# A change to a kernel

A Trainium2 kernel in Tile for eight cores. Each change is traced through the code before it is run; then its result is given, and at the end why.

## The inputs

From the reference program:

~~~python
D_MODEL = 2048
BATCH = 1
SEQ = 256
DEPTH = 2
RET_HEAD_DIM = 256
RET_HEADS = (D_MODEL // 2) // RET_HEAD_DIM
RET_WIDTH = RET_HEADS * RET_HEAD_DIM
RET_CHUNK = 128
POOL_WINDOWS = (2, 4, 8, 16)
POOL_WIDTH = D_MODEL - RET_WIDTH
POOL_GROUP = POOL_WIDTH // len(POOL_WINDOWS)
EVEN_IN = 4 * RET_WIDTH + POOL_WIDTH
ATTN_HEAD_DIM = 64
ATTN_Q_HEADS = D_MODEL // ATTN_HEAD_DIM
ATTN_KV_HEADS = ATTN_Q_HEADS // 8
ATTN_GROUP = ATTN_Q_HEADS // ATTN_KV_HEADS
ATTN_Q_WIDTH = ATTN_Q_HEADS * ATTN_HEAD_DIM
ATTN_KV_WIDTH = ATTN_KV_HEADS * ATTN_HEAD_DIM
ODD_IN = ATTN_Q_WIDTH + 2 * ATTN_KV_WIDTH
WINDOW = 128
ATTN_BLOCK = 128
D_FF = 5632
CONV_WIDTH = 3
N_EVEN = (DEPTH + 1) // 2
N_ODD = DEPTH // 2
DEEPNORM_ALPHA = (2 * DEPTH) ** 0.25
DEEPNORM_BETA = (8 * DEPTH) ** -0.25
LN_EPS = 1e-5
kernel_name = 'hybrid_retention_pool_swa_sink_convffn'
_drawn_inputs = setup_float32
def setup_float32(seed: int = 0) -> dict:
    key = jax.random.key(0)
    ks = jax.random.split(key, 16)
    def nrm(k, shape, scale):
        return jax.random.normal(k, shape, jnp.float32) * scale
    return {
        'x': nrm(ks[0], (BATCH, SEQ, D_MODEL), 1.0),
        'ln_gain': 1.0 + nrm(ks[1], (DEPTH, 2, D_MODEL), 0.02),
        'ln_bias': nrm(ks[2], (DEPTH, 2, D_MODEL), 0.02),
        'even_w_in': nrm(ks[3], (N_EVEN, D_MODEL, EVEN_IN), D_MODEL ** -0.5),
        'pool_w': nrm(ks[4], (N_EVEN, len(POOL_WINDOWS), POOL_GROUP, POOL_GROUP), POOL_GROUP ** -0.5),
        'pool_scale': 1.0 + nrm(ks[5], (N_EVEN, POOL_WIDTH), 0.1),
        'even_w_out': nrm(ks[6], (N_EVEN, D_MODEL, D_MODEL), DEEPNORM_BETA * D_MODEL ** -0.5),
        'attn_w_qkv': nrm(ks[7], (N_ODD, D_MODEL, ODD_IN), D_MODEL ** -0.5),
        'attn_b_qkv': nrm(ks[8], (N_ODD, ODD_IN), 0.02),
        'attn_sinks': nrm(ks[9], (N_ODD, ATTN_Q_HEADS), 0.5),
        'attn_w_out': nrm(ks[10], (N_ODD, ATTN_Q_WIDTH, D_MODEL), DEEPNORM_BETA * ATTN_Q_WIDTH ** -0.5),
        'ffn_w_in': nrm(ks[11], (DEPTH, D_MODEL, 2 * D_FF), D_MODEL ** -0.5),
        'ffn_conv_w': nrm(ks[12], (DEPTH, CONV_WIDTH, 2 * D_FF), CONV_WIDTH ** -0.5),
        'ffn_conv_b': nrm(ks[13], (DEPTH, 2 * D_FF), 0.02),
        'ffn_w_out': nrm(ks[14], (DEPTH, D_FF, D_MODEL), DEEPNORM_BETA * D_FF ** -0.5),
    }
def setup_float32(seed=0):
    import zlib
    import numpy as np
    out = dict(_drawn_inputs(seed))
    spreads = {}
    factors = {'attn_b_qkv': 8.0, 'attn_sinks': 5.103, 'ffn_conv_b': 6.075}
    for name, (base, spread) in spreads.items():
        noise = np.random.default_rng([zlib.crc32(name.encode()), seed]).standard_normal(out[name].shape)
        drawn = base * np.exp(spread * noise) if base else spread * noise
        out[name] = jnp.asarray(drawn.astype(out[name].dtype))
    for name, factor in factors.items():
        out[name] = (out[name] * factor).astype(out[name].dtype)
    return out
def setup_inputs():
    return {k: jnp.asarray(v).astype(jnp.bfloat16) for k, v in setup_float32(0).items()}
~~~

## The kernel

This version passes the check below.

~~~python
import math
import numpy as np
import ml_dtypes
import concourse.bass as bass
from concourse import mybir
from concourse.libnrt import (
    TRN2_NUM_CORES_PER_NODE,
    PhysicalAddress,
    get_dma_mask_from_physical,
    logical_to_physical_core_id,
)
from concourse.kernels.custom_comms.operand import DstId, remote_transfer
BF = mybir.dt.bfloat16
F32 = mybir.dt.float32
ALU = mybir.AluOpType
AF = mybir.ActivationFunctionType
AX = mybir.AxisListType
D = 2048
S = 256
KB = D // 128
ALPHA = float((2 * 2) ** 0.25)
EPS = 1e-5
FF = 5632
FC = FF // 8
NCH = 2
N = S // NCH
NG = N + 2
IN_FLIGHT = 1100 * 1024
ALLC = ("core_a", "core_b", "hbm")
PAIR = ("core_a", "core_b")
def input_shard_spec():
    return {
        "ln_gain": (None, None, ALLC),
        "ln_bias": (None, None, ALLC),
        "even_w_in": (None, "hbm", None),
        "pool_w": (None, PAIR, None, "hbm"),
        "pool_scale": (None, ALLC),
        "attn_sinks": (None, ALLC),
        "attn_w_out": (None, ALLC, None),
        "ffn_w_out": (None, ALLC, None),
    }
def _tables():
    j = np.arange(128)[:, None].astype(np.float64)
    i = np.arange(128)[None, :].astype(np.float64)
    dec = np.zeros((4, 128, 256))
    pool = np.zeros((4, 128, 384))
    for h in range(4):
        lg = math.log1p(-(2.0 ** (-5.0 - h)))
        sc = 256.0 ** -0.5
        dec[h, :, :128] = np.where(i >= j, np.exp(lg * np.maximum(i - j, 0)), 0.0) * sc
        dec[h, :, 128:] = np.exp(lg * (128 + i - j)) * sc
        w = (2, 4, 8, 16)[h]
        t = np.arange(256)[None, :]
        s = np.arange(256)[:, None]
        p = ((s <= t) & (s > t - w)) / np.minimum(t + 1, w) - (s == t)
        pool[h, :, :256] = p[:128]
        pool[h, :, 256:] = p[128:, 128:]
    slopes = (2.0 ** (-8.0 / 32)) ** np.arange(1, 33)
    slo = np.broadcast_to(slopes.reshape(8, 1, 4), (8, 128, 4)).astype(np.float32)
    hi = slo.astype(ml_dtypes.bfloat16).astype(np.float32)
    slo = np.concatenate([hi, slo - hi], axis=2)
    qi = np.arange(128)[:, None]
    kj = np.arange(256)[None, :]
    delta = 128 + qi - kj
    nd = np.where((delta >= 0) & (delta < 128), -delta, -1e30)
    return (
        dec.astype(np.float32),
        pool.astype(ml_dtypes.bfloat16),
        np.ascontiguousarray(slo).astype(np.float32),
        nd.astype(ml_dtypes.bfloat16),
        np.eye(128).astype(ml_dtypes.bfloat16),
    )
def _pair_plan():
    plans = []
    for slot in (0, 1):
        phys = [logical_to_physical_core_id(lg, slot, trn_type="TRN2") for lg in range(TRN2_NUM_CORES_PER_NODE)]
        to = {}
        for lg, ps in enumerate(phys):
            pd = phys[lg ^ 1]
            to[ps] = (pd, get_dma_mask_from_physical(ps, pd))
        plans.append(to)
    return plans
def kernel(tc, ins, outs):
    nc = tc.nc
    out = outs[0]
    G = [list(range(8))]
    dec_np, pool_np, slo_np, nd_np, id_np = _tables()
    dec_d = nc.inline_tensor(dec_np, name="dec_t")
    pool_d = nc.inline_tensor(pool_np, name="pool_t")
    slo_d = nc.inline_tensor(slo_np, name="slo_t")
    nd_d = nc.inline_tensor(nd_np, name="nd_t")
    id_d = nc.inline_tensor(id_np, name="id_t")
    ET = mybir.EngineType
    with (
        tc.sbuf_pool(name="const", bufs=1) as cp,
        tc.sbuf_pool(name="win", bufs=4) as wip,
        tc.sbuf_pool(name="win1", bufs=2) as wip1,
        tc.sbuf_pool(name="win2", bufs=2) as wip2,
        tc.sbuf_pool(name="wout", bufs=8) as wop,
        tc.sbuf_pool(name="act", bufs=1) as ap_,
        tc.sbuf_pool(name="tmp", bufs=2) as tp,
        tc.sbuf_pool(name="tmp1", bufs=1) as tp1,
        tc.sbuf_pool(name="tmp3", bufs=3) as tp3,
        tc.psum_pool(name="ps", bufs=5) as pp,
        tc.psum_pool(name="ps2", bufs=2) as pp2,
        tc.psum_pool(name="ps3", bufs=1) as pp3,
    ):
        flight = []
        def wait_for(d, name, reason):
            tc.add_manual_dep(d.ins, name,
                              mybir.DependencyInfo(mybir.DependencyClass.Sync, mybir.DependencyReason.DATA), reason=reason)
        def ld(out, in_, limit=IN_FLIGHT):
            d = nc.sync.dma_start(out=out, in_=in_)
            size = 2 * math.prod(out.shape)
            left = limit - size
            for prev, n in reversed(flight):
                if left < n:
                    wait_for(d, prev, "few loads in flight")
                    break
                left -= n
            flight.append((d.ins.name, size))
            return d
        queue = []
        def later(out, in_):
            queue.append((out, in_))
        def pump(size=None, after=None, limit=IN_FLIGHT):
            while queue and (size is None or size > 0):
                o, i = queue.pop(0)
                d = ld(o, i, limit)
                if after is not None:
                    wait_for(d, after.ins.name, "behind an exchange")
                    after = None
                if size is not None:
                    size -= 2 * math.prod(o.shape)
        ident = cp.tile([128, 128], BF, name="ident")
        ld(out=ident[:], in_=id_d[:, :])
        pid = nc.sync.partition_id()
        pair = pid // 2
        half = pid % 2
        krows = lambda a: a.rearrange("(k p) c -> p k c", p=128)
        xin_t = wop.tile([128, D], BF, name="wout")
        xin = [xin_t[:, c * 1024:(c + 1) * 1024] for c in range(NCH)]
        for c in range(NCH):
            ld(out=xin[c], in_=ins["x"][0, c * N:(c + 1) * N, bass.ds(half * 1024, 1024)])
        ewin = ins["even_w_in"]
        win0 = []
        for g, ks in enumerate(((0, 2, 4), (4, 8))):
            t = wip1.tile([128, 8192], BF, name="win1") if g == 0 else wip2.tile([128, 7168], BF, name="win2")
            tv = t[:, 0:5120].rearrange("p (k c) -> p k c", k=4)
            for k, e in zip(ks, ks[1:]):
                rows = slice(k * 128, e * 128)
                for b in range(5):
                    ld(out=tv[:, k - 4 * g:e - 4 * g, b * 256:(b + 1) * 256],
                       in_=krows(ewin[0, rows, bass.ds(b * 1024 + pair * 256, 256)]))
            win0 += [tv[:, k, :] for k in range(4)]
        dec = cp.tile([128, 256], F32, name="dec")
        ld(out=dec[:], in_=dec_d[bass.ds(pair, 1), :, :].rearrange("o p f -> (o p) f"))
        pmat = cp.tile([128, 384], BF, name="pmat")
        ld(out=pmat[:], in_=pool_d[bass.ds(pair, 1), :, :].rearrange("o p f -> (o p) f"))
        pw = cp.tile([128, 2, 128], BF, name="pw")
        ld(out=pw[:], in_=krows(ins["pool_w"][0, 0, :, :]))
        psc_b = cp.tile([128, 1], BF, name="psc_b")
        ld(out=psc_b[:], in_=ins["pool_scale"][0, :].rearrange("(p b) -> p b", b=1))
        ewo = ins["even_w_out"]
        wout0 = []
        for k in range(2):
            t = wop.tile([128, D], BF, name="wout")
            later(out=t[:], in_=ewo[0, bass.ds(k * 1024 + pid * 128, 128), :])
            wout0.append(t[:])
        snd_t = ap_.tile([128, NCH, 8, 2 * N], BF, name="snd")
        snd = [snd_t[:, c] for c in range(NCH)]
        PW = 1280
        snd_f = snd_t[:].rearrange("p c r f -> p (c r f)")
        psnd = snd_f[:, 0:2 * PW].rearrange("p (c f) -> p c f", c=2)
        xo_in = snd_f[:, 2 * PW:2 * PW + NCH * 256].rearrange("p (c f) -> p c f", c=NCH)
        later(out=xo_in, in_=ins["x"][0, :, bass.ds(pid * 256, 256)].rearrange("(c p) f -> p c f", p=N))
        slo = cp.tile([128, 8], F32, name="slo")
        later(out=slo[:], in_=slo_d[bass.ds(pid, 1), :, :].rearrange("o p f -> (o p) f"))
        nd = cp.tile([128, 256], BF, name="nd")
        later(out=nd[:], in_=nd_d[:, :])
        lng_b = cp.tile([128, 2, 4, 2], BF, name="lng_b")
        for gi, nm in enumerate(("ln_gain", "ln_bias")):
            later(out=lng_b[:, gi, :, :], in_=ins[nm][:, :, :].rearrange("l s (b p) -> p (l s) b", p=128))
        def load_conv(l):
            t = cp.tile([8, FC], BF, name=f"cwr{l}")
            for b in range(2):
                later(out=t[b * 4:b * 4 + 3, :], in_=ins["ffn_conv_w"][l, :, bass.ds(b * FF + pid * FC, FC)])
                later(out=t[b * 4 + 3:b * 4 + 4, :], in_=ins["ffn_conv_b"][l:l + 1, bass.ds(b * FF + pid * FC, FC)])
            return t
        def load_ffn_in(l):
            fw = ins["ffn_w_in"]
            cwr = load_conv(l)
            win = []
            for g, (c0, n, kk) in enumerate(((0, 256, 4), (256, 448, 2))):
                if g == 0:
                    ts = [wip.tile([128, 4096], BF, name="win") for b in range(2)]
                else:
                    ts = [wip1.tile([128, 8192], BF, name="win1"), wip2.tile([128, 7168], BF, name="win2")]
                tv = [t[:].rearrange("p (k c) -> p k c", k=KB) for t in ts]
                for b in range(2):
                    for k in range(0, KB, kk):
                        later(out=tv[b][:, k:k + kk, 0:n],
                              in_=krows(fw[l, k * 128:(k + kk) * 128, bass.ds(b * FF + pid * FC + c0, n)]))
                win.append(tv)
            return win, cwr
        def load_ffn_out(l):
            wo = []
            for k in range(6):
                n = 128 if k < 5 else 64
                t = wop.tile([128, D], BF, name="wout")
                for h in range(2):
                    later(out=t[0:n, h * 1024:(h + 1) * 1024],
                       in_=ins["ffn_w_out"][l, k * 128:k * 128 + n, h * 1024:(h + 1) * 1024])
                wo.append(t[:])
            return wo
        ffn0 = load_ffn_in(0)
        wo0 = load_ffn_out(0)
        n_ffn0 = len(queue)
        wq = cp.tile([128, KB, 384], BF, name="wq")
        qw = ins["attn_w_qkv"]
        for k in range(0, KB, 4):
            later(out=wq[:, k:k + 4, 0:256], in_=krows(qw[0, k * 128:(k + 4) * 128, bass.ds(pid * 256, 256)]))
            later(out=wq[:, k:k + 4, 256:320], in_=krows(qw[0, k * 128:(k + 4) * 128, bass.ds(2048 + pair * 64, 64)]))
            later(out=wq[:, k:k + 4, 320:384], in_=krows(qw[0, k * 128:(k + 4) * 128, bass.ds(2304 + pair * 64, 64)]))
        bq = cp.tile([128, 3], BF, name="bq")
        bqi = ins["attn_b_qkv"]
        later(out=bq[:, 0:2], in_=bqi[0, bass.ds(pid * 256, 256)].rearrange("(b p) -> p b", p=128))
        for hh in range(2):
            later(out=bq[hh * 64:hh * 64 + 64, 2:3],
               in_=bqi[0, bass.ds(2048 + hh * 256 + pair * 64, 64)].rearrange("(p i) -> p i", i=1))
        snk_b = cp.tile([128, 4], BF, name="snk_b")
        later(out=snk_b[:], in_=ins["attn_sinks"][0:1, :].broadcast_to((128, 4)))
        wao = []
        for k in range(2):
            t = wop.tile([128, D], BF, name="wout")
            later(out=t[:], in_=ins["attn_w_out"][0, k * 128:(k + 1) * 128, :])
            wao.append(t[:])
        ones = cp.tile([128, 128], BF, name="ones")
        identf = cp.tile([128, 128], F32, name="identf")
        nhalf = cp.tile([128, 1], F32, name="nhalf")
        lng = cp.tile([128, 2, 4, 2], F32, name="lng")
        psc = cp.tile([128, 1], F32, name="psc")
        nsnk = cp.tile([128, 4], F32, name="nsnk")
        diag = cp.tile([128, 8, 128], BF, name="diag")
        bqf = cp.tile([128, 3], F32, name="bqf")
        snk = cp.tile([128, 4], F32, name="snk")
        cwf = cp.tile([128, 4, 11], F32, name="cwf")
        dummy = cp.tile([128, 1], F32, name="dummy")
        rs = [ap_.tile([128, 8, 2 * N], BF, name=f"rs{c}") for c in range(NCH)]
        ag = [ap_.tile([128, 8, 2, NG], BF, name=f"ag{c}") for c in range(NCH)]
        zs = [ap_.tile([128, 2, NG], BF, name=f"zs{c}") for c in range(NCH)]
        RM = [ap_.tile([128, 2, N], F32, name=f"RM{c}") for c in range(NCH)]
        base = [ap_.tile([128, N], BF, name=f"base{c}") for c in range(NCH)]
        corr = ap_.tile([128, 12, N], BF, name="corr")
        halo = ap_.tile([128, 6, 2, 2], BF, name="halo")
        sr = [ap_.tile([128, 8, 2], F32, name=f"sr{c}") for c in range(NCH)]
        prcv = [ap_.tile([128, PW], BF, name=f"prcv{c}") for c in range(NCH)]
        xo = [ap_.tile([128, 2, N], BF, name=f"xo{c}") for c in range(NCH)]
        mm = nc.tensor.matmul
        pst = pp3.tile([128, 512], F32, name="pst")
        def warm(n):
            for _ in range(2 * n):
                mm(pst[:, 384:512], ones[:], ones[:], start=True, stop=True)
        def acc():
            return pp.tile([128, 512], F32, name="acc")
        def table(func):
            nc.scalar.activation(dummy[:], nhalf[:], func)
        with (
            tc.collective(
                replica_groups=G,
                shared_outs=[t[:] for t in rs] + [t[:] for t in ag] + [t[:] for t in sr] + [t[:] for t in prcv],
                sems=4 * NCH * 3 + NCH,
            ) as cc,
            tc.manual_schedule(engines={ET.PE, ET.DVE, ET.Activation, ET.Pool}),
        ):
            sems = list(cc.sems)
            nc.vector.memset(ones[:], 1.0)
            warm(18)
            nc.vector.memset(nhalf[:], -0.5)
            for c in range(NCH):
                nc.gpsimd.memset(base[c][:], 0.0)
            nc.gpsimd.memset(corr[:], 0.0)
            table(AF.Silu)
            nc.gpsimd.tensor_copy(identf[:], ident[:])
            def xk(c, kb):
                return ag[c][:, kb // 2, kb % 2, :]
            xT = [ag[c][:].rearrange("p r b n -> p (r b) n")[:, :, 0:N] for c in range(NCH)]
            for c in range(NCH):
                for g4 in range(2):
                    pt = pp2.tile([128, 4, N], BF, name="tr")
                    for q in range(4):
                        kb = g4 * 4 + q
                        nc.tensor.transpose(pt[:, q, :], xin[c][:, kb * 128:(kb + 1) * 128], ident[:])
                    eng = nc.vector.tensor_copy if g4 % 2 == 0 else nc.scalar.copy
                    eng(xT[c][:, g4 * 4:g4 * 4 + 4, :], pt[:])
                    warm(4)
            pqk = [acc() for _ in range(NCH)]
            pvg = [acc() for _ in range(NCH)]
            pu = acc()
            for k in range(KB // 2):
                for c in range(NCH):
                    for m in range(4):
                        mm(pqk[c][:, m * N:(m + 1) * N], win0[k][:, m * 128:(m + 1) * 128], xT[c][:, k, :],
                           start=(k == 0 and m == 0), stop=(k == KB // 2 - 1), skip_group_check=True)
                    mm(pvg[c][:], xT[c][:, k, :], win0[k][:, 512:1024], start=(k == 0), stop=(k == KB // 2 - 1))
                    mm(pu[:, c * 256:(c + 1) * 256], xT[c][:, k, :], win0[k][:, 1024:1280],
                       start=(k == 0 and c == 0), stop=(k == KB // 2 - 1), skip_group_check=True)
            ffn1 = load_ffn_in(1)
            warm(24)
            pump(800 * 1024)
            hs, last = [], {}
            for c in range(NCH):
                nc.scalar.copy(psnd[:, c, 0:512], pqk[c][:])
                nc.vector.tensor_copy(psnd[:, c, 512:1024], pvg[c][:])
                last["p2p"] = nc.scalar.copy(psnd[:, c, 1024:1280], pu[:, c * 256:(c + 1) * 256])
            pump(2200 * 1024, after=last["p2p"])
            plans = _pair_plan()
            for c in range(NCH):
                psem = sems[4 * NCH * 3 + c]
                for arm in tc.SwitchCoreId(
                    [ET.Pool], n=TRN2_NUM_CORES_PER_NODE if plans[0] == plans[1] else 4 * TRN2_NUM_CORES_PER_NODE
                ):
                    pd, mask = plans[arm.node_id_4 & 1][arm.pa.phys]
                    pa_ = PhysicalAddress.from_phys(pd)
                    cc.remote_dma_fused([remote_transfer(
                        dst_ids=[DstId(rid=pa_.rid, pnc=pa_.pnc)], dma_engine_mask=mask,
                        remote_sem=psem.sem, src=psnd[:, c, :], dst=prcv[c][:])])
                cc.wait_inc(psem, 16, acquire=[prcv[c][:]])
            for c in range(NCH):
                h = prcv[c]
                nc.vector.tensor_add(h[:], psnd[:, c, :], h[:])
                hs.append(h)
            sg = []
            for c in range(NCH):
                t = ap_.tile([128, 256], BF, name=f"sg{c}")
                nc.scalar.activation(t[:], hs[c][:, 768:1024], AF.Silu)
                sg.append(t)
            table(AF.Gelu)
            nc.gpsimd.tensor_copy(psc[:], psc_b[:])
            own = nc.tensor.partition_id()
            own = (own % 2) * 128
            def residual_in(c):
                pt = pp2.tile([128, 4, N], BF, name="tr")
                for b in range(2):
                    nc.tensor.transpose(pt[:, b, :], xo_in[:, c, b * 128:(b + 1) * 128], ident[:])
                nc.vector.tensor_copy(xo[c][:], pt[:, 0:2, :])
            def out_proj(c, ys, ws):
                for g4 in range(4):
                    po = acc()
                    for q in range(4):
                        m = g4 * 4 + q
                        for i, (y, w) in enumerate(zip(ys, ws)):
                            kk = y.shape[0]
                            mm(po[:, q * N:(q + 1) * N], w[0:kk, m * 128:(m + 1) * 128], y,
                               start=(i == 0), stop=(i == len(ys) - 1))
                    eng = nc.vector.tensor_copy if g4 % 2 == 0 else nc.scalar.copy
                    last["out"] = eng(snd[c][:, 2 * g4:2 * g4 + 2, :].rearrange("p a b -> p (a b)"), po[:])
                    yield
            def exchange_ln(si, c, pe_sum):
                s0, s1, s2 = sems[(si * NCH + c) * 3:(si * NCH + c) * 3 + 3]
                inc = cc.remote_dma_broadcast_einops(rs[c][:], snd[c][:], remote_sem=s0,
                                                     rearrange="R p S f -> S p R f")
                cc.wait_inc(s0, inc, acquire=[rs[c][:]])
                if si < 3:
                    nc.gpsimd.tensor_copy(zs[c][:, :, N:NG].rearrange("p b g -> p g b"), lng_b[:, :, si, :])
                yield
                if pe_sum:
                    pz = acc()
                    for r in range(8):
                        mm(pz[:, 0:2 * N], ident[:], rs[c][:, r, :], start=(r == 0), stop=(r == 7))
                    total = pz[:, 0:2 * N]
                else:
                    a1 = tp1.tile([128, 4, 2 * N], BF, name="a1")
                    nc.vector.tensor_add(a1[:], rs[c][:, 0:4, :], rs[c][:, 4:8, :])
                    a2 = tp1.tile([128, 2, 2 * N], BF, name="a2")
                    nc.vector.tensor_add(a2[:], a1[:, 0:2, :], a1[:, 2:4, :])
                    a3 = tp.tile([128, 2 * N], BF, name="a3")
                    nc.vector.tensor_add(a3[:], a2[:, 0, :], a2[:, 1, :])
                    total = a3[:]
                z = tp.tile([128, 2, N], BF, name="z")
                nc.vector.scalar_tensor_tensor(z[:].rearrange("p a b -> p (a b)"),
                                               xo[c][:].rearrange("p a b -> p (a b)"), ALPHA, total,
                                               ALU.mult, ALU.add)
                if si < 3:
                    nc.scalar.mul(zs[c][:, 0, 0:N], z[:, 0, :], lng[:, 0, si, 0:1])
                    last["z"] = nc.vector.tensor_scalar(zs[c][:, 1, 0:N], z[:, 1, :], lng[:, 0, si, 1:2], None, ALU.mult)
                    inc = cc.remote_dma_broadcast_einops(
                        ag[c][:].rearrange("p r b n -> p r (b n)"), zs[c][:].rearrange("p b n -> p (b n)"),
                        remote_sem=s2, repeat="R p f -> S p R f")
                    cc.wait_inc(s2, inc, acquire=[ag[c][:]])
                zq = tp.tile([128, 2, N], BF, name="zq")
                nc.scalar.activation(zq[:], z[:], AF.Square)
                yield
                for j, src in enumerate((z, zq)):
                    for b in range(2):
                        mm(pst[:, j:j + 1], src[:, b, :], ones[:, 0:1], start=(b == 0), stop=(b == 1))
                row = tp.tile([128, 2], F32, name="row")
                nc.scalar.mul(row[:], pst[:, 0:2], 1.0 / D)
                inc = cc.remote_dma_broadcast_einops(sr[c][:], row[:], remote_sem=s1, repeat="R p f -> S p R f")
                cc.wait_inc(s1, inc, acquire=[sr[c][:]])
                yield
                sm = tp.tile([128, 2], F32, name="sm")
                nc.vector.tensor_reduce(sm[:], sr[c][:].rearrange("p r f -> p f r"), AX.X, ALU.add)
                nv = tp.tile([128, 1], F32, name="nv")
                nc.vector.scalar_tensor_tensor(nv[:], sm[:, 0:1], sm[:, 0:1], sm[:, 1:2], ALU.mult, ALU.subtract)
                ve = tp.tile([128, 1], F32, name="ve")
                nc.vector.tensor_scalar(ve[:], nv[:], -1.0, EPS, ALU.mult, ALU.add)
                rm = tp.tile([128, 4], F32, name="rm")
                nc.gpsimd.tensor_tensor(rm[:, 0:1], ve[:], nhalf[:], ALU.pow)
                nc.vector.tensor_scalar(rm[:, 2:3], sm[:, 0:1], -1.0, None, ALU.mult)
                nc.vector.tensor_mul(rm[:, 3:4], ve[:], rm[:, 0:1])
                nc.vector.tensor_mul(rm[:, 1:2], rm[:, 2:3], rm[:, 0:1])
                yield
                if si < 3:
                    mm(pst[0:2, 256:384], rm[:, 2:4], identf[:], start=True, stop=True)
                for j in range(2):
                    mm(pst[:, j * N:(j + 1) * N], rm[:, j:j + 1].broadcast_to((128, 128)), identf[:], start=True, stop=True)
                bc = lambda t, j: t[:, j * N:(j + 1) * N].rearrange("p (o n) -> p o n", o=1).broadcast_to((128, 2, N))
                if si < 3:
                    nc.vector.tensor_copy(base[c][0:2, :], pst[0:2, 256:384])
                    rmf = RM[c][:].rearrange("p a n -> p (a n)")
                    nc.scalar.copy(rmf, pst[:, 0:2 * N])
                    yield
                    t1 = tp1.tile([128, 2, N], F32, name="t1")
                    nc.gpsimd.tensor_mul(t1[:], z[:], bc(rmf, 0))
                    nc.gpsimd.tensor_add(t1[:], t1[:], bc(rmf, 1))
                    for b in range(2):
                        nc.gpsimd.tensor_scalar(xo[c][:, b, :], t1[:, b, :], lng[:, 0, si, b:b + 1],
                                                lng[:, 1, si, b:b + 1], ALU.mult, ALU.add)
                    yield
                    return
                yield
                t1 = tp1.tile([128, 2, N], F32, name="t1")
                nc.vector.tensor_mul(t1[:], z[:], bc(pst, 0))
                nc.vector.tensor_add(t1[:], t1[:], bc(pst, 1))
                nc.scalar.activation(xo[c][:, 0, :], t1[:, 0, :], AF.Identity,
                                     scale=lng[:, 0, si, 0:1], bias=lng[:, 1, si, 0:1])
                nc.vector.tensor_scalar(xo[c][:, 1, :], t1[:, 1, :], lng[:, 0, si, 1:2],
                                        lng[:, 1, si, 1:2], ALU.mult, ALU.add)
                pt = pp2.tile([128, 4, N], BF, name="tr")
                for b in range(2):
                    nc.tensor.transpose(pt[:, b, :], xo[c][:, b, :], ident[:])
                ft = tp.tile([128, 256], BF, name="a3")
                nc.vector.tensor_copy(ft[:].rearrange("p (a b) -> p a b", a=2), pt[:, 0:2, :])
                inc = cc.remote_dma_broadcast_einops(rs[c][:], ft[:], remote_sem=s2, repeat="R p f -> S p R f")
                cc.wait_inc(s2, inc, acquire=[rs[c][:]])
                nc.sync.dma_start(out=out[0, c * N:(c + 1) * N, :].rearrange("p (r f) -> p r f", r=8), in_=rs[c][:])
                yield
            def run(gen):
                for _ in gen:
                    pass
            ys = [[ap_.tile([128, N], BF, name=f"y{c}_{i}") for i in range(6)] for c in range(NCH)]
            def norm_rows(ph, slots, nb, bias=None):
                wc = tp.tile([128, 3, 2], BF, name="wc")
                cols = ph.rearrange("p (b n) -> p b n", n=NG)[:, :, N:NG]
                if bias is None:
                    nc.vector.tensor_copy(wc[:, 0:nb, :], cols)
                else:
                    nc.vector.tensor_copy(wc[:, 0:nb, 0:1], cols[:, :, 0:1])
                    nc.vector.tensor_add(wc[:, 0:nb, 1], cols[:, :, 1], bias)
                yield
                pt = pp2.tile([128, 4, N], BF, name="tr")
                for b in range(nb):
                    nc.tensor.transpose(pt[0:2, b, :], wc[:, b, :], ident[:])
                nc.scalar.copy(corr[0:2, slots:slots + nb, :], pt[0:2, 0:nb, :])
                yield
            def ffn_in(win, seq):
                def main(c, i, b, ph):
                    nn = NG if c == 0 else N
                    for k in range(KB):
                        if i < 2:
                            w = win[0][b][:, k, i * 128:(i + 1) * 128]
                        elif i < 5:
                            w = win[1][b][:, k, (i - 2) * 128:(i - 1) * 128]
                        else:
                            w = win[1][0][:, k, 384:512]
                        mm(ph[:, b * NG:b * NG + nn], w, xk(c, k)[:, 0:nn], start=(k == 0 and b == 0),
                           stop=(k == KB - 1), skip_group_check=True)
                def corrected(c, i, ph):
                    for b in range(2 if i < 5 else 1):
                        mm(ph[:, b * NG:b * NG + N], corr[:, 2 * i + b, :], base[c][:], start=False, stop=True,
                           skip_group_check=True)
                def conv(c, i, ph):
                    nb = 2 if i < 5 else 1
                    hb = tp3.tile([128, 2, 2 + N], BF, name="hb")
                    nc.scalar.copy(hb[:, 0:nb, 0:2], halo[:, i, 0:nb, :])
                    nc.vector.tensor_mul(hb[:, 0:nb, 2:2 + N],
                                         ph[:, 0:nb * NG].rearrange("p (b n) -> p b n", n=NG)[:, :, 0:N],
                                         RM[c][:, 0:1, :].broadcast_to((128, nb, N)))
                    cis = [b * 5 + i if i < 5 else 10 for b in range(nb)]
                    t0 = tp.tile([128, 2, N], BF, name="cv")
                    t2 = tp.tile([128, 2, N], BF, name="cx")
                    for b, ci in enumerate(cis):
                        nc.scalar.activation(t0[:, b, :], hb[:, b, 2:2 + N], AF.Identity, scale=cwf[:, 2, ci:ci + 1],
                                             bias=cwf[:, 3, ci:ci + 1])
                        nc.gpsimd.tensor_scalar(t2[:, b, :], hb[:, b, 0:N], cwf[:, 0, ci:ci + 1], None, ALU.mult)
                    if c == 0:
                        nc.scalar.copy(halo[:, i, 0:nb, :], hb[:, 0:nb, N:N + 2])
                    yield
                    t1 = tp.tile([128, 2, N], BF, name="cw")
                    for b, ci in enumerate(cis):
                        nc.vector.tensor_scalar(t1[:, b, :], hb[:, b, 1:1 + N], cwf[:, 1, ci:ci + 1], None, ALU.mult)
                    nc.vector.tensor_add(t0[:, 0:nb, :], t0[:, 0:nb, :], t1[:, 0:nb, :])
                    nc.vector.tensor_add(t1[:, 0:nb, :], t0[:, 0:nb, :], t2[:, 0:nb, :])
                    hc = [t1[:, b, :] for b in range(2)]
                    m = 128 if i < 5 else 64
                    ge = tp.tile([128, N], BF, name="ge")
                    nc.scalar.activation(ge[0:m, :], hc[0][0:m, :], AF.Gelu)
                    if i < 5:
                        val = hc[1]
                    else:
                        nc.vector.tensor_copy(hc[1][0:64, :], hc[0][64:128, :])
                        val = hc[1][0:64, :]
                    yield
                    nc.vector.tensor_mul(ys[c][i][0:m, :], ge[0:m, :], val)
                    yield
                ahead, late = None, []
                def advance(new):
                    if new:
                        g = conv(*new)
                        next(g)
                        late.append(g)
                    for g in late[:-1] if new else late[:]:
                        next(g)
                        next(g)
                        late.remove(g)
                for c, i in seq:
                    ph = acc()
                    main(c, i, 0, ph)
                    yield
                    if ahead:
                        next(ahead[3])
                    if i < 5:
                        main(c, i, 1, ph)
                    ready, ahead_new = [], None
                    if ahead:
                        corrected(*ahead[:3])
                        ready.append(ahead[:3])
                    if c == 0:
                        nb = 2 if i < 5 else 1
                        rows = norm_rows(ph[:, 0:nb * NG], 2 * i, nb)
                        next(rows)
                        ahead_new = (c, i, ph, rows)
                    else:
                        corrected(c, i, ph)
                        ready.append((c, i, ph))
                    ahead = ahead_new
                    for r in ready:
                        advance(r)
                    yield
                if ahead:
                    next(ahead[3])
                    corrected(*ahead[:3])
                    advance(ahead[:3])
                advance(None)
            def mixer(c, res):
                qT = lambda b, cc_: hs[cc_][:, b * N:(b + 1) * N]
                kT = lambda b, cc_: hs[cc_][:, 256 + b * N:256 + (b + 1) * N]
                ps = acc()
                for j in range(c + 1):
                    for b in range(2):
                        mm(ps[:, j * N:(j + 1) * N], kT(b, j), qT(b, c), start=(b == 0), stop=(b == 1))
                pq = acc()
                for b in range(2):
                    for j in range(c + 1):
                        off = 256 if j == 1 else c * 128
                        mm(pq[:, b * N:(b + 1) * N], hs[j][:, 1024 + b * 128:1152 + b * 128], pmat[:, off:off + 128],
                           start=(j == 0), stop=(j == c))
                sT = tp.tile([128, 2, N], BF, name="pT")
                for j in range(c + 1):
                    dd = dec[:, 0:128] if j == c else dec[:, 128:256]
                    nc.vector.tensor_mul(sT[:, j, :], ps[:, j * N:(j + 1) * N], dd)
                pl = tp.tile([128, 2, N], BF, name="yat")
                nc.scalar.copy(pl[:].rearrange("p a b -> p (a b)"), pq[:, 0:2 * N])
                yield
                py = acc()
                for j in range(c + 1):
                    mm(py[:, 0:256], sT[:, j, :], hs[j][:, 512:768], start=(j == 0), stop=(j == c))
                pz = acc()
                for b in range(2):
                    mm(pz[:, 0:N], pw[:, b, :], pl[:, b, :], start=(b == 0), stop=(b == 1))
                yp = tp.tile([128, N], BF, name="yp")
                nc.scalar.mul(yp[:], pz[:, 0:N], psc[:, 0:1])
                bst = tp.tile([128, 6], F32, name="bst")
                nc.vector.bn_stats(bst[:], py[:, 0:256])
                mv = tp.tile([128, 2], F32, name="mv")
                nc.vector.bn_aggr(mv[:], bst[:])
                ve = tp.tile([128, 1], F32, name="ve")
                nc.vector.tensor_scalar(ve[:], mv[:, 1:2], EPS, None, ALU.add)
                rr = tp.tile([128, 1], F32, name="rr")
                nc.gpsimd.tensor_tensor(rr[:], ve[:], nhalf[:, 0:1], ALU.pow)
                yc = tp1.tile([128, 256], F32, name="yc")
                nc.vector.scalar_tensor_tensor(yc[:], py[:, 0:256], mv[:, 0:1], sg[c][:], ALU.subtract, ALU.mult)
                yg = tp.tile([128, 256], BF, name="yg")
                nc.vector.tensor_scalar(yg[:], yc[:], rr[:, 0:1], None, ALU.mult)
                yield
                pt = pp2.tile([128, 4, N], BF, name="tr")
                nc.tensor.transpose(pt[:, 0, :], yg[:, bass.ds(own, 128)], ident[:])
                yr = tp.tile([128, N], BF, name="yr")
                nc.vector.tensor_copy(yr[:], pt[:, 0, :])
                res += [yr[:], yp[:]]
                yield
            exs = {}
            def start(si, c, pe_sum=True):
                exs[si, c] = exchange_ln(si, c, pe_sum)
                next(exs[si, c])
            def step(si, c):
                next(exs[si, c])
            nc.gpsimd.tensor_copy(lng[:], lng_b[:])
            y0, y1 = [], []
            m0, m1 = mixer(0, y0), mixer(1, y1)
            next(m0)
            next(m0)
            warm(4)
            next(m1)
            next(m0)
            run(out_proj(0, y0, wout0))
            start(0, 0)
            pump(1024 * 1024, after=last["out"])
            residual_in(0)
            next(m1)
            step(0, 0)
            pump(256 * 1024, after=last["z"])
            next(m1)
            residual_in(1)
            for n, _ in enumerate(out_proj(1, y1, wout0)):
                if n == 1:
                    step(0, 0)
            start(0, 1)
            pump(after=last["out"])
            qa = ap_.tile([128, 4, N], BF, name="qa")
            kv = ap_.tile([128, S], BF, name="kv")
            va_ = ap_.tile([128, NCH, 64], BF, name="va_")
            def attn_prep():
                nc.gpsimd.memset(qa[64:128, :, :], 0.0)
                nc.gpsimd.tensor_copy(snk[:], snk_b[:])
                nc.gpsimd.tensor_scalar(nsnk[:], snk[:], -1.0, None, ALU.mult)
                for j in range(8):
                    nc.gpsimd.tensor_scalar(diag[:, j, :], ident[:], slo[:, j:j + 1], None, ALU.mult)
            def ffn_prep(win, wo):
                nc.gpsimd.memset(halo[:], 0.0)
                nc.gpsimd.memset(wo[5][64:128, :], 0.0)
                for c in range(NCH):
                    nc.gpsimd.memset(ys[c][5][64:128, :], 0.0)
                pt = pp2.tile([128, 4, N], BF, name="tr")
                ptf = pt[:].rearrange("p a b -> p (a b)")
                for i in range(6):
                    w = 128 if i < 5 else 64
                    nc.tensor.transpose(ptf[0:w, i * 8:i * 8 + 8], win[1][:, i * 128:i * 128 + w], ident[0:8, 0:8])
                nc.vector.tensor_copy(cwf[:, :, 0:10].rearrange("p q (b i) -> p i b q", b=2),
                                      ptf[:, 0:40].rearrange("p (i b q) -> p i b q", i=5, b=2))
                for b in range(2):
                    nc.vector.tensor_copy(cwf[b * 64:b * 64 + 64, :, 10], ptf[0:64, 40 + b * 4:44 + b * 4])
            def pack_tail(win):
                nc.vector.tensor_copy(win[0][1][0][:, :, 448:512], win[0][1][1][:, :, 384:448])
            ya = [[y[:] for y in ys[c]] for c in range(NCH)]
            ffn_prep(ffn0, wo0)
            warm(4)
            seq = [(0, 0), (0, 1), (1, 0), (1, 1)] + [(c, i) for c in range(2) for i in range(2, 6)]
            for n, _ in enumerate(ffn_in(ffn0[0], seq)):
                if n == 0:
                    step(0, 0)
                if n == 1:
                    step(0, 0)
                    step(0, 1)
                if n in (2, 3, 4):
                    step(0, 1)
                if n == 13:
                    pack_tail(ffn0)
                if n == 16:
                    attn_prep()
            table(AF.Exp)
            step(0, 0)
            run(out_proj(0, ya[0], wo0))
            start(1, 0, pe_sum=False)
            step(0, 1)
            for n, _ in enumerate(out_proj(1, ya[1], wo0)):
                if n == 0:
                    step(1, 0)
                if n in (2, 3):
                    step(1, 0)
            start(1, 1, pe_sum=False)
            wo1 = load_ffn_out(1)
            pump()
            def attn_chunk(c):
                nk = (c + 1) * N
                k0 = 128 if c == 0 else 0
                hg = 4 if c == 0 else 2
                sc = [acc() for _ in range(4 // hg)]
                pss = [sc[h // hg][:, (h % hg) * nk:(h % hg + 1) * nk] for h in range(4)]
                for h in range(4):
                    first = (h == 0) if c == 0 else (h % 2 == 0)
                    for j in range(2):
                        mm(pss[h], diag[:, j * 4 + h, :], nd[:, k0:256], start=(first and j == 0), stop=False,
                           skip_group_check=True)
                pa = acc()
                nn = NG if c == 0 else N
                yield
                for m in range(3):
                    for k in range(KB):
                        mm(pa[:, m * NG:m * NG + nn], wq[:, k, m * 128:(m + 1) * 128], xk(c, k)[:, 0:nn],
                           start=(k == 0 and m == 0), stop=(k == KB - 1), skip_group_check=True)
                    if c == 0 and m == 1:
                        g = norm_rows(pa[:, 0:2 * NG], 0, 2, bq[:, 0:2])
                        next(g)
                if c == 0:
                    next(g)
                    g = norm_rows(pa[:, 2 * NG:3 * NG], 2, 1, bq[:, 2:3])
                    next(g)
                    next(g)
                yield
                for m in range(3):
                    mm(pa[:, m * NG:m * NG + N], corr[:, m, :], base[c][:], start=False, stop=True, skip_group_check=True)
                nc.vector.tensor_mul(kv[:, c * N:(c + 1) * N], pa[:, 2 * NG:2 * NG + N], RM[c][:, 0, :])
                for h in range(4):
                    pb, m = (h % 2) * 64, h // 2
                    nc.vector.scalar_tensor_tensor(qa[0:64, h, :], pa[pb:pb + 64, m * NG:m * NG + N], 0.125,
                                                   RM[c][pb:pb + 64, 0, :], ALU.mult, ALU.mult)
                warm(5)
                ptt = pp2.tile([128, 4, N], BF, name="tr")
                nc.tensor.transpose(ptt[:, 0, :], kv[:, c * N:(c + 1) * N], ident[:])
                nc.scalar.copy(va_[:, c, :], ptt[:, 0, 64:128])
                mx = tp.tile([128, 4], F32, name="mx")
                nm = tp.tile([128, 4], F32, name="nm")
                ls = tp.tile([128, 4], F32, name="ls")
                es = tp.tile([128, 4], F32, name="es")
                rd = tp.tile([128, 4], F32, name="rd")
                for h in range(4):
                    mm(pss[h], qa[:, h, :], kv[:, 0:nk], start=False, stop=True,
                       skip_group_check=True)
                P = tp1.tile([128, 4, 256], BF, name="a1")
                for g in range(0, 4, hg):
                    nc.vector.tensor_reduce(mx[:, g:g + hg], sc[g // hg][:].rearrange("p (h k) -> p h k", h=hg), AX.X, ALU.max)
                    nc.vector.scalar_tensor_tensor(nm[:, g:g + hg], mx[:, g:g + hg], -1.0, nsnk[:, g:g + hg], ALU.mult, ALU.min)
                    for h in range(g, g + hg):
                        nc.scalar.activation(P[:, h, 0:nk], pss[h], AF.Exp, bias=nm[:, h:h + 1], accum_out=ls[:, h:h + 1])
                nc.vector.tensor_add(es[:], snk[:], nm[:])
                nc.scalar.activation(es[:], es[:], AF.Exp)
                yield
                if c == 1:
                    warm(8)
                po = acc()
                ptt = None
                hp = 4 // (c + 1)
                for g in range(0, 4, hp):
                    ptt = pp2.tile([128, 4, N], BF, name="tr")
                    for h in range(g, g + hp):
                        for j in range(c + 1):
                            nc.tensor.transpose(ptt[:, (h - g) * (c + 1) + j, :], P[:, h, j * N:(j + 1) * N], ident[:])
                    pT = tp.tile([128, 4, N], BF, name="pT4")
                    for e in range(2):
                        eng = nc.vector.tensor_copy if e == 0 else nc.scalar.copy
                        eng(pT[:, 2 * e:2 * e + 2, :], ptt[:, 2 * e:2 * e + 2, :])
                    for h in range(g, g + hp):
                        for j in range(c + 1):
                            mm(po[:, h * 64:(h + 1) * 64], pT[:, (h - g) * (c + 1) + j, :], va_[:, j, :],
                               start=(j == 0), stop=(j == c))
                nc.vector.tensor_add(rd[:], ls[:], es[:])
                nc.vector.reciprocal(rd[:], rd[:])
                yt = tp.tile([128, 4, 64], BF, name="yg")
                nc.vector.tensor_mul(yt[:], po[:, 0:256].rearrange("p (h d) -> p h d", h=4),
                                     rd[:].rearrange("p (h o) -> p h o", o=1).broadcast_to((128, 4, 64)))
                ptt = pp2.tile([128, 4, N], BF, name="tr")
                for m in range(2):
                    nc.tensor.transpose(ptt[:, m, :], yt[:].rearrange("p h d -> p (h d)")[:, m * 128:(m + 1) * 128], ident[:])
                yat = tp.tile([128, 2, N], BF, name="yat")
                nc.vector.tensor_copy(yat[:], ptt[:, 0:2, :])
                yield from out_proj(c, [yat[:, 0, :], yat[:, 1, :]], wao)
            a0, a1 = attn_chunk(0), attn_chunk(1)
            next(a0)
            step(1, 0)
            next(a0)
            step(1, 1)
            step(1, 0)
            next(a0)
            step(1, 1)
            next(a1)
            next(a1)
            step(1, 1)
            for n, _ in enumerate(a0):
                if n == 1:
                    step(1, 1)
                    step(1, 1)
                if n == 2:
                    next(a1)
            start(2, 0, pe_sum=False)
            table(AF.Gelu)
            ffn_prep(ffn1, wo1)
            for n, _ in enumerate(a1):
                if n == 0:
                    step(2, 0)
                if n in (1, 3):
                    step(2, 0)
            pack_tail(ffn1)
            start(2, 1, pe_sum=False)
            g = ffn_in(ffn1[0], [(0, i) for i in range(6)] + [(1, i) for i in range(6)])
            for n, _ in enumerate(g):
                if n == 0:
                    step(2, 0)
                if n in (1, 3, 6, 8):
                    step(2, 1)
                if n == 13:
                    step(2, 0)
                    run(out_proj(0, ya[0], wo1))
                    start(3, 0, pe_sum=False)
                if n in (15, 17, 19, 20, 22):
                    step(3, 0)
            step(2, 1)
            run(out_proj(1, ya[1], wo1))
            start(3, 1)
            for _ in range(5):
                step(3, 1)
~~~

## The check

Each version is built for the chip and then run in the instruction-level simulator with its race detector on. The run must end, and the outputs must be finite and agree with the reference within bounds. A version can fail by a data race, a semaphore race, a deadlock, NaN or inf, wrong values, a read of memory that it has not written, or a refusal by the build. The simulator fills memory that was never written with NaN and refuses most reads of bytes that still belong to an earlier tile. Tile gives a tile its slot at its first write; tiles of one tag take their slots in the order in which the code first writes them, while other ready work may be reordered; a deadlock over slots is found when the kernel is built. The race detector takes semaphore waits and drains, with what follows from them, as order. Queue order serves between TensorE's matmuls and transposes, except in the row-tile case below; on another engine it does not order a compute instruction's write after an earlier compute instruction's read, whatever the distance. It also counts as data races, when nothing orders them, two engines on one PSUM bank and 32-partition quadrant, reads included; two matmuls from different row tiles of one tiling mode into one bank and quadrant; and two Pool instructions in which different Q7 cores both read or both write the same 16 partitions, the cores being counted from each operand's start partition. A wait on an engine's compute instruction covers its earlier compute instructions. Most reads of SBUF or PSUM bytes last written under another tensor's name are refused, padding included.

## Change 1, to the kernel above

~~~diff
--- before.py
+++ after.py
@@ -345,16 +345,21 @@
                     nc.tensor.transpose(pt[:, b, :], xo_in[:, c, b * 128:(b + 1) * 128], ident[:])
                 nc.vector.tensor_copy(xo[c][:], pt[:, 0:2, :])
             def out_proj(c, ys, ws):
-                for g4 in range(4):
-                    po = acc()
+                po = [acc() for _ in range(4)]
+                first = len(ys) - 2
+                def part(g4, lo, hi):
                     for q in range(4):
                         m = g4 * 4 + q
-                        for i, (y, w) in enumerate(zip(ys, ws)):
-                            kk = y.shape[0]
-                            mm(po[:, q * N:(q + 1) * N], w[0:kk, m * 128:(m + 1) * 128], y,
-                               start=(i == 0), stop=(i == len(ys) - 1))
+                        for i in range(lo, hi):
+                            mm(po[g4][:, q * N:(q + 1) * N], ws[i][:, m * 128:(m + 1) * 128], ys[i],
+                               start=(i == 0 and q == 0), stop=(i == len(ys) - 1), skip_group_check=True)
+                if first:
+                    for g4 in range(4):
+                        part(g4, 0, first)
+                for g4 in range(4):
+                    part(g4, first, len(ys))
                     eng = nc.vector.tensor_copy if g4 % 2 == 0 else nc.scalar.copy
-                    last["out"] = eng(snd[c][:, 2 * g4:2 * g4 + 2, :].rearrange("p a b -> p (a b)"), po[:])
+                    last["out"] = eng(snd[c][:, 2 * g4:2 * g4 + 2, :].rearrange("p a b -> p (a b)"), po[g4][:])
                     yield
             def exchange_ln(si, c, pe_sum):
                 s0, s1, s2 = sems[(si * NCH + c) * 3:(si * NCH + c) * 3 + 3]
@@ -515,27 +520,26 @@
                     nc.vector.tensor_mul(ys[c][i][0:m, :], ge[0:m, :], val)
                     yield
                 ahead, late = None, []
-                def advance(new):
-                    if new:
-                        g = conv(*new)
-                        next(g)
-                        late.append(g)
-                    for g in late[:-1] if new else late[:]:
+                def convolve():
+                    for g in late:
                         next(g)
                         next(g)
-                        late.remove(g)
+                    late.clear()
+                def evacuate(r):
+                    late.append(conv(*r))
+                    next(late[-1])
                 for c, i in seq:
                     ph = acc()
                     main(c, i, 0, ph)
+                    convolve()
                     yield
                     if ahead:
                         next(ahead[3])
                     if i < 5:
                         main(c, i, 1, ph)
-                    ready, ahead_new = [], None
                     if ahead:
                         corrected(*ahead[:3])
-                        ready.append(ahead[:3])
+                    ahead_new = None
                     if c == 0:
                         nb = 2 if i < 5 else 1
                         rows = norm_rows(ph[:, 0:nb * NG], 2 * i, nb)
@@ -543,16 +547,17 @@
                         ahead_new = (c, i, ph, rows)
                     else:
                         corrected(c, i, ph)
-                        ready.append((c, i, ph))
+                    if ahead:
+                        evacuate(ahead[:3])
+                    if c == 1:
+                        evacuate((c, i, ph))
                     ahead = ahead_new
-                    for r in ready:
-                        advance(r)
                     yield
                 if ahead:
                     next(ahead[3])
                     corrected(*ahead[:3])
-                    advance(ahead[:3])
-                advance(None)
+                    evacuate(ahead[:3])
+                convolve()
             def mixer(c, res):
                 qT = lambda b, cc_: hs[cc_][:, b * N:(b + 1) * N]
                 kT = lambda b, cc_: hs[cc_][:, 256 + b * N:256 + (b + 1) * N]
@@ -768,6 +773,7 @@
                 yield from out_proj(c, [yat[:, 0, :], yat[:, 1, :]], wao)
             a0, a1 = attn_chunk(0), attn_chunk(1)
             next(a0)
+            warm(10)
             step(1, 0)
             next(a0)
             step(1, 1)
@@ -783,13 +789,12 @@
                     step(1, 1)
                 if n == 2:
                     next(a1)
-            start(2, 0, pe_sum=False)
+            start(2, 0)
             table(AF.Gelu)
             ffn_prep(ffn1, wo1)
+            step(2, 0)
             for n, _ in enumerate(a1):
-                if n == 0:
-                    step(2, 0)
-                if n in (1, 3):
+                if n in (0, 2):
                     step(2, 0)
             pack_tail(ffn1)
             start(2, 1, pe_sum=False)
@@ -801,12 +806,15 @@
                     step(2, 1)
                 if n == 13:
                     step(2, 0)
+                if n == 15:
                     run(out_proj(0, ya[0], wo1))
                     start(3, 0, pe_sum=False)
-                if n in (15, 17, 19, 20, 22):
+                if n in (18, 20, 22, 23):
                     step(3, 0)
             step(2, 1)
-            run(out_proj(1, ya[1], wo1))
+            for n, _ in enumerate(out_proj(1, ya[1], wo1)):
+                if n == 0:
+                    step(3, 0)
             start(3, 1)
             for _ in range(5):
                 step(3, 1)
~~~

### Trace

1. Hunks in order.
- `out_proj`: `po = [acc() for _ in range(4)]`, a first pass over `ys[0:first]` for all four banks, then a second pass with the copies. It touches tag `acc` (5 PSUM banks) and the start flags, and `w[0:kk]` becomes `ws[i][:]`.
- `ffn_in`: `advance` splits into `convolve` and `evacuate`. It touches tags `hb`, `cv`, `cx`, `cw`, `ge`, plus `halo`, `corr` and `ys`.
- `warm(10)` after `next(a0)`: `pst[:, 384:512]`.
- `start(2, 0)` now has `pe_sum=True`, and its second step moves before `a1`'s tail.
- FFN 1: `out_proj(0)` and `start(3, 0)` move from n == 13 to n == 15. The (3,0) steps move to 18, 20, 22, 23 and one inside `out_proj(1)`.

2. Do the new start flags lose a sum? For the FFN, len(ys) is 6, so first = 4. In bank g4, q=0, i=0 has start and clears the whole 2 KiB bank over four quadrants. For q=1..3, i=0 has no start, but those columns' bits are clear, so it overwrites; i=1..3 then add. The second pass, i=4,5, adds to set bits. The Trainium skill's PSUM page gives this idiom (one `first_mm` per bank, disjoint columns). Keeping a start per q with q-outer order split into two passes would have lost sums; `start=(i == 0 and q == 0)` avoids it. For two-element lists first = 0, `if first:` is skipped, and the second pass runs i=0,1.

3. Are the rows of `ws[i][:]` all written? `ya` holds `y[:]` of [128, N] tiles, so kk was already 128. `ffn_prep` memsets `wo[5][64:128]` and `ys[c][5][64:128]`, and the DMA and conv write rows 0:64. Nothing new is read.

4. Can four open `acc` banks starve a fifth user? FFN `out_proj(0)` for layer 0 runs after the generator ends, when every `ph` has been read by the `hb` multiply earlier in the code. In layer 0 `out_proj(1)`, the interleaved `step(1, 0)` calls have `pe_sum=False` and take no `acc`. In layer 1 the call at n == 15 is made with `ahead` None: item 7 is (1,1), which was evacuated before its second yield, so no live `ph` needs later work. The interleaved `step(3, 0)` in `out_proj(1)` is the final section, which uses `tr`, not `acc`. For attention the four tiles are created early, but a slot comes at first write, so `next(a1)` at n == 2 meets the same pressure as one tile per trip would give. No cycle.

5. The convolution order, layer 0: (0,0),(0,1),(1,0),(1,1),(0,2)...
- Item 0 leaves `ahead`.
- Item 1 corrects (0,0) and evacuates it; `late` holds 1.
- Item 2 runs `convolve` on it, then evacuates (0,1) and (1,0); `late` holds 2.
- Item 3 convolves both, then evacuates (1,1).
- Item 8, (1,2), evacuates (0,5) and (1,2), again 2.
- After item 11 a final `convolve()` finishes (1,5).

`late` never exceeds 2, matching the two slots of `cv` and `cx`; `hb` has three. A third `cv` is first written only after `convolve` has issued both readers. The generator has three yields: `evacuate` takes one and `convolve` two, so the `ys` multiply is issued.

6. Does (1,i) read `halo[i]` before (0,i) wrote it? In item 2, (1,0) reads halo 0, written by (0,0)'s evacuation in item 1. In layer 1, item 6 evacuates (0,5) before (1,0), and (1,5) comes at item 11. Written first in each case. `base[1]` for (1,0) in layer 0 is written in the fifth section of (0,1), at n == 4, before `corrected`.

7. Is `ya[0][5]` ready at n == 15? (0,5) is evacuated in item 6 (n = 12 to 13), and item 7's `convolve()` issues its multiply before n == 14. The old place, n == 13, would now read it too early; the move to 15 closes that.

8. `start(2, 0)`: the second step now sits between `a1`'s third section, which wrote `P` under tag `a1` (one slot), and its fourth, which reads it. With `pe_sum=False` the tile `a1` would wait for `P` while the DVE queue held up `P`'s readers. `pe_sum=True` takes `acc` instead; at that point `sc`, `pa` and `a0`'s banks all have their readers issued. The `scalar_tensor_tensor` has one PSUM input. `xo[0]` comes from section 6 of (1,0), counted: 1 start, 2–4 in `out_proj(1)`, 5 after `warm(10)`, 6 before `a0`'s third section.

9. Does the earlier broadcast overwrite a peer's `ag[0]` still in use? It follows receipt of `rs[0]` from every core. Each core sends that after `a0`'s `out_proj`, whose inputs depend on its finished `xk(0, k)` reads. Every core issues its send before its wait, so this is no deadlock.

10. Section counts.
- (2,0): 1 start, 2 direct, 3 and 4 at `a1` n = 0, 2, 5 at FFN n = 0 (`base`, `RM` before `corrected` after n = 2), 6 at n = 13.
- (3,0): 1 at n = 15, then 18, 20, 22, 23 give 2–5, and `out_proj(1)` gives 6, its last yield. Trips reach n = 23 with 12 items, so none is skipped.
- (2,1): 2–5 at n = 1, 3, 6, 8, and 6 after the loop.

The third `z`, at n = 18, reuses the slot of (2,0), finished at 13. `t1` has one slot and its two users are consecutive.

11. `pst` between (3,0) section 5 (n = 23) and its readers in section 6: only the final `convolve`, `step(2, 1)` section 6 and one `out_proj` group intervene, none touching `pst`. `warm(10)` writes columns 384:512 with start; it clears bits but not data, and `row` had already been issued as the reader of columns 0:2. Tile serializes engines on one bank.

12. (3,0) section 6 broadcasts into peers' `rs[0]`. It follows `sr` from all cores, which each sent after its adds over `rs[0]`. (3,0)'s `rs` send follows `ag` from all, sent after the peers summed `rs`. Both orders hold.

13. Weighing: no fault was found. The riskiest access is `part`'s two-pass accumulation over four banks, closed by the single `start` per bank; next is the moved `step(2, 0)`, closed by `pe_sum=True`. The forecast is a pass.

Verdict before the run: it passes the check (chance of passing: 87 in 100).

### Result

The version passed the check.

## Why change 1 passed

A near version deadlocked:

~~~text
concourse.bass_interp.DeadlockException: Deadlock detected!
Tile a1_2413 (needed by I-2414, InstTensorTensor from kernel.py::379) is waiting for a slot of tag 'a1' (without tag= or offset=, a tile's tag is its name) of pool 'tmp1' (bufs=1); all of that tag's slots are held by a1_2375.
If the tiles on a line above must be live at the same time, raise bufs= for their tag or give some of them another tag.
Core 0, ins I-2416, InstTensorTensor from kernel.py::381 deadlocked waiting for instruction I-2414, InstTensorTensor from kernel.py::379 to complete in instruction I-2416
[cut]
~~~

From that version to this one:

~~~diff
--- before.py
+++ after.py
@@ -790,5 +790,5 @@
                 if n == 2:
                     next(a1)
-            start(2, 0, pe_sum=False)
+            start(2, 0)
             table(AF.Gelu)
             ffn_prep(ffn1, wo1)
@@ -807,7 +807,8 @@
                 if n == 13:
                     step(2, 0)
+                if n == 15:
                     run(out_proj(0, ya[0], wo1))
                     start(3, 0, pe_sum=False)
-                if n in (16, 19, 21, 23):
+                if n in (18, 20, 22, 23):
                     step(3, 0)
             step(2, 1)
~~~

The easiest place to break was `start(2, 0)` with its second section moved ahead of the tail of `a1`. At n == 2, `next(a1)` runs the section that writes `P`, a tile of tag `a1` in `tmp1`, which has one slot. The next `step(2, 0)` comes before the transposes that read `P`.

With `pe_sum=False` that step writes a new `a1` tile on VectorE. The near version's message says `a1_2413` waits while `a1_2375` holds the slot; the message gives only the tile's name, but tiles of one tag are first written in code order, and the `a1` tile before this one in the code is `P` of `attn_chunk(1)`.

The code closes the cycle. For c = 1 the second group's transposes of `P` stand on the PE queue behind matmuls that need `pT` of the first group, half of which a VectorE copy writes. That copy stands behind the blocked add. The plain `start(2, 0)` takes `pe_sum=True`, sums on TensorE into an `acc` bank and never asks for the slot. The slot rule comes from the message, the order from the code.

The two-pass `out_proj` holds because the single start per bank, `start=(i == 0 and q == 0)`, precedes disjoint column writes. The Trainium skill's PSUM page allows this.

The move of `out_proj(0, ya[0], wo1)` to n == 15 also matters: at n == 13, `ys[0][5]` would still hold layer 0 values (not run separately).

On a chip. No chip run of this version is shown, and a pass in the simulator leaves that open.

The trace in hindsight. The forecast was right, and step 8 decided it by naming the `a1` slot that `pe_sum=True` avoids. Step 10 is loose: "`t1` has one slot and its two users are consecutive". All eight exchanges write a `t1`; from (2,0) on there are four, and each has its readers issued in the same section. The section counts recount correctly: (3,0) takes 1 at n = 15, 2 to 5 at 18, 20, 22 and 23, and 6 in `out_proj(1)`. Step 7 also stands, since the convolution of (0,5) finishes in item 7 before n == 14. Step 11 undercounts with "one `out_proj` group": before the `step(3, 0)` at n == 0, the new `out_proj` has run the first pass of `part` on all four banks and the second pass on the first. None of that touches `pst`, so the conclusion of step 11 holds. The result settles the bank pressure of step 4 and the order arguments of steps 9 and 12 for the simulator.

To carry over. When a section of a generator is moved between another's write and read of a tile, check every tag it allocates for a single slot the other still holds, and whether that tile's readers wait on the engine that would block.
